# A change to a kernel

A Trainium2 kernel in raw Bass. Each change is traced through the code before it is run; then its result is given, and at the end why.

## The inputs

From the reference program:

~~~python
D_MODEL = 1024
BATCH = 1
SEQ = 1024
DEPTH = 2
DEC_BATCH = 1
DEC_SEQ = 256
PAST_LEN = 128
GRID_W = 64
HD = 64
H_A = 4
Q_LORA = 256
KV_LORA = 128
NOPE_A = 64
ROPE_A = 32
V_A = 64
H_B = 4
DIL_PATTERNS = ((128, 1), (512, 4), (2048, 16))
N_BUCKETS = 32
MAX_DISTANCE = 1024
H_C = 8
KV_C = 2
D_MIX = H_A * V_A + H_B * HD + H_C * HD
IN_SIZES = (Q_LORA, KV_LORA, ROPE_A, H_B * HD, H_B * HD, H_B * HD, H_C * HD, KV_C * HD, KV_C * HD)
N_IN = sum(IN_SIZES)
D_FF = 2816
CONV_W = 3
Q_BLOCK = 128
ROPE_THETA = 10000.0
EPS = 1e-6
kernel_name = 'hybrid_parallel_encoder'
_drawn_inputs = setup_inputs
def setup_inputs(seed: int = 0) -> dict:
    key = jax.random.key(seed)
    ks = jax.random.split(key, 20)
    f32 = jnp.float32
    def nrm(k, shape, scale):
        return jax.random.normal(k, shape, f32) * scale
    def gain(k, shape):
        return 1.0 + 0.05 * jax.random.normal(k, shape, f32)
    return {
        'x_prompt': nrm(ks[0], (BATCH, SEQ, D_MODEL), 1.0),
        'x_sample': nrm(ks[1], (DEC_BATCH, DEC_SEQ, D_MODEL), 1.0),
        'rel_bias': nrm(ks[2], (N_BUCKETS, H_B), 0.5),
        'norm_mix_pre': gain(ks[3], (DEPTH, D_MODEL)),
        'norm_mix_post': gain(ks[4], (DEPTH, D_MODEL)),
        'w_in': nrm(ks[5], (DEPTH, D_MODEL, N_IN), D_MODEL ** -0.5),
        'q_lora_norm': gain(ks[6], (DEPTH, Q_LORA)),
        'w_uq': nrm(ks[7], (DEPTH, Q_LORA, H_A * (NOPE_A + ROPE_A)), Q_LORA ** -0.5),
        'kv_norm': gain(ks[8], (DEPTH, KV_LORA)),
        'w_ukv': nrm(ks[9], (DEPTH, KV_LORA, H_A * (NOPE_A + V_A)), KV_LORA ** -0.5),
        'c_q_norm': gain(ks[10], (DEPTH, HD)),
        'c_k_norm': gain(ks[11], (DEPTH, HD)),
        'w_out': nrm(ks[12], (DEPTH, D_MIX, D_MODEL), D_MIX ** -0.5),
        'norm_ffn_pre': gain(ks[13], (DEPTH, D_MODEL)),
        'norm_ffn_post': gain(ks[14], (DEPTH, D_MODEL)),
        'w_up': nrm(ks[15], (DEPTH, D_MODEL, 2 * D_FF), D_MODEL ** -0.5),
        'conv_w': nrm(ks[16], (DEPTH, CONV_W, 2 * D_FF), CONV_W ** -0.5),
        'conv_b': nrm(ks[17], (DEPTH, 2 * D_FF), 0.01),
        'w_down': nrm(ks[18], (DEPTH, D_FF, D_MODEL), D_FF ** -0.5),
    }
def setup_inputs(seed=0):
    import zlib
    import numpy as np
    out = dict(_drawn_inputs(seed))
    spreads = {}
    factors = {'conv_b': 4.592}
    for name, (base, spread) in spreads.items():
        noise = np.random.default_rng([zlib.crc32(name.encode()), seed]).standard_normal(out[name].shape)
        drawn = base * np.exp(spread * noise) if base else spread * noise
        out[name] = __import__('jax').numpy.asarray(drawn.astype(out[name].dtype))
    for name, factor in factors.items():
        out[name] = (out[name] * factor).astype(out[name].dtype)
    return out
~~~

## The kernel

This version passes the check below. Parts that the changes do not touch are left out, as marked.

~~~python
import math
from contextlib import ExitStack
import numpy as np
import concourse.bass as bass
from concourse import mybir
from concourse.alu_op_type import AluOpType as ALU
F32 = mybir.dt.float32
F32R = mybir.dt.float32r
ACT = mybir.ActivationFunctionType
AX = mybir.AxisListType
P = 128
D = 1024
DEPTH = 2
SEGS = ((0, 1024), (1024, 256))
T = 1280
BLOCKS = ((0, 512), (512, 512), (1024, 256))
KC = D // P
NT = T // P
H_A, H_B, H_C = 4, 4, 8
HEADS = H_A + H_B + H_C
D_FF = 2816
FF_PAIRS = D_FF // (2 * P)
EPS = 1e-6
MASKED = -1e30
N_DIST = 2048
# ... lines 26 to 38 stand in the diff
    pass
def place_buffers(nc, c):
    at = [(nc.sbuf_base + 31) // 32 * 32]
    def take(name, shape, dt=F32):
        t = nc.alloc_sbuf_tensor_at(name, shape, dt, offset=at[0])
        at[0] += 4 * int(np.prod(shape[1:]))
        at[0] = (at[0] + 31) // 32 * 32
        return t
    c.ident = take("ident", [P, P])
# ... lines 48 to 59 left out
    c.hh = take("hh", [P, KC, T], F32R)
    c.hl = take("hl", [P, KC, T], F32R)
    raw_at = at[0]
    c.raw = [take(f"raw{i}", [P, KC, P]) for i in range(2)]
# ... lines 64 to 77 left out
    at[0] = after_y
# ... lines 79 to 82 left out
    at[0] = cb_at + 4 * 4 * KC * P
# ... lines 84 to 92 left out
    at[0] = arena
    c.stage = [take(f"stage{i}", [P, T]) for i in range(3)]
# ... lines 95 to 98 left out
    c.pln = take("pln", [P, T])
    after_common = at[0]
    c.lat = [take(f"lat{i}", [P, T]) for i in range(3)]
    c.lath = take("lath", [P, 3, T], F32R)
    c.latl = take("latl", [P, 3, T], F32R)
    c.kv_raw = take("kv_raw", [P, 512])
    c.kv_hi, c.kv_lo = take("kv_hi", [P, 512], F32R), take("kv_lo", [P, 512], F32R)
    assert at[0] <= end
    at[0] = after_common
    c.rot = [take(f"rot{i}", [P, T]) for i in range(2)]
    c.st2 = [take(f"st2_{i}", [P, T]) for i in range(2)]
    projections_end = at[0]
    at[0] = raw_at
# ... lines 112 to 117 left out
    at[0] = arena
    k1_1, k2_1, q1_2 = take("k1_1", [P, T], F32R), take("k2_1", [P, T], F32R), take("q1_2", [P, T], F32R)
    c.q1 = [take("q1_0", [P, T], F32R), q1_1, q1_2]
    c.q2 = [take("q2_0", [P, T], F32R), q2_1, take("q2_2", [P, T], F32R)]
    c.k1 = [take("k1_0", [P, T], F32R), k1_1]
# ... lines 123 to 137 stand in the diff
    c.mw_hi += [take(f"mw_hi{n}", [P, KC, P], F32R) for n in range(2, KC)]
# ... lines 139 to 146 left out
    at[0] = cb_at
    c.acc_final = [take(f"acc_final{i}", [P, 512]) for i in range(2)]
    c.end_squares = [take(f"end_squares{i}", [P, 512]) for i in range(6)]
    at[0] = cb_at
# ... lines 151 to 158 left out
def bank(c, b, w=512, rows=slice(0, P), off=0):
    return c.ps[rows, b * 512 + off:b * 512 + off + w]
def end_phase(nc, sems):
    nums = [s.num for s in sems]
    nc.multi_engine_barrier(list(nc.engines), sems_to_clear=range(min(nums), max(nums) + 1))
def product(pe, out, pairs, after_chunk=None):
    for k, (wh, wl, xh, xl) in enumerate(pairs):
        pe.matmul(out, wh, xh, start=(k == 0), stop=False)
        pe.matmul(out, wh, xl, start=False, stop=False)
        last = pe.matmul(out, wl, xh, start=False, stop=(k == len(pairs) - 1))
        if after_chunk and k < len(pairs) - 1:
            after_chunk(k)
    return last
def project(pe, c, slot, half, after_block=None, after_chunk=None):
    for b, (t0, w) in enumerate(BLOCKS):
        last = product(pe, bank(c, 3 * half + b, w),
                       [(c.wh[slot][:, k, :], c.wl[slot][:, k, :], c.hh[:, k, t0:t0 + w], c.hl[:, k, t0:t0 + w])
                        for k in range(KC)], (lambda k: after_chunk(b, k)) if after_chunk else None)
        if after_block and b < 2:
            after_block(b)
    return last
# ... lines 180 to 185 left out
def take_input(nc, c):
# ... lines 187 to 190 left out
    TURN_BANKS = (6, 7, 2, 5)
    GROUPS = [(256 * j, (0, 0, 1, 1, 2)[j], 256 * (j % 2) if j < 4 else 0) for j in range(5)]
# ... lines 193 to 211 left out
        raw_arrived = [sem("raw_arrived0"), sem("raw_arrived1")]
        stored, line_stored = sem("stored"), sem("line_stored")
# ... lines 214 to 221 left out
        w_hi, w_lo, unit_done = sem("w_hi"), sem("w_lo"), sem("unit_done")
# ... lines 223 to 481 left out
LOW_ON_DVE = (1, 4, 6)
# ... lines 483 to 492 stand in the diff
ROW_TILES = ((0, 4), (8, 10), (4, 8))
# ... lines 494 to 501 left out
    col = (i * 2 + unit // 2) * P + (unit % 2) * D_FF
    return c.w_up[bass.ds(L, 1), :, bass.ds(col, P)].rearrange("a (k p) n -> p (a k) n", p=P)
def load_weights(sp, c, n, dst, src, raw_arrived, w_lo, ready=0):
# ... lines 505 to 507 left out
def split_hi(act, c, n, raw_arrived, w_used, w_hi, part=lambda t: t[:], arrivals=None, ready=0, done=0):
# ... lines 509 to 513 left out
def split_lo(pool, c, n, w_hi, w_lo, part=lambda t: t[:], ready=0):
    pool.wait_ge(w_hi, n + 1 - ready)
    pool.tensor_tensor(part(c.wl[n % 2]), part(c.raw[n % 2]), part(c.wh[n % 2]).bitcast(F32), ALU.subtract).then_inc(w_lo, 1)
def latent_projections(nc, c, L):
    HQ, HV = 96, 128
    def query_part(t):
# ... lines 520 to 526 stand in the diff
        q_arrived, kv_arrived, head_arrived = sem("q_arrived"), sem("kv_arrived"), [sem("head_arrived0"), sem("head_arrived1")]
        q_hi, q_lo, kv_hi, kv_lo = sem("query_w_hi"), sem("query_w_lo"), sem("key_w_hi"), sem("key_w_lo")
        head_hi, head_lo = sem("head_w_hi"), sem("head_w_lo")
        w_used, first_copied = sem("w_used"), sem("first_copied")
        tables, unit_done, evacuated, squared = sem("tables"), sem("unit_done"), sem("evacuated"), sem("squared")
        aux_done, aux_read_act, aux_read_dve = sem("aux_done"), sem("aux_read_act"), sem("aux_read_dve")
        root, normed, lat_hi, lat_lo = sem("root"), sem("normed"), sem("lat_hi"), sem("lat_lo")
        cos_done, roped = sem("cos_done"), sem("roped")
        stored = [sem(f"stored{i}") for i in range(3)]
        with nc.Block() as block:
            @block.sync
            def _(sp):
# ... lines 539 to 551 left out
                sp.dma_start(c.raw[0][:], head_unit(c, L, 0)).then_inc(head_arrived[0], 16)
                sp.wait_ge(roped, 1)
# ... lines 554 to 564 stand in the diff
            def _(pe):
                def aux(x, lhs_rhs, rows, w):
# ... lines 567 to 588 left out
                for j, (unit, col, chunks, row) in enumerate(outs):
# ... lines 590 to 600 left out
                    if j == 0:
                        pe.wait_ge(evacuated, 3)
                        for b, (t0, w) in enumerate(BLOCKS):
                            aux(6 + b, [(c.perm_a[0:32, 0:32], c.stage[0][0:32, t0:t0 + w])], slice(0, 32), w)
                    if j == 1:
# ... lines 606 to 611 stand in the diff
                    t0, w = BLOCKS[b]
# ... lines 613 to 637 left out
                act.wait_ge(w_used, 2)
                act.activation(c.stage[0][0:32, :], unit_psum(c, 1, rows=slice(0, 32)), ACT.Copy).then_inc(evacuated, 1)
# ... lines 640 to 646 stand in the diff
                        act.wait_ge(stored[j % 3], 16 * (j // 3))
                    act.activation(c.stage[j % 3][:], unit_psum(c, m % 2), ACT.Copy).then_inc(evacuated, 1)
                    if j in (1, 3):
# ... lines 650 to 655 stand in the diff
                pool.tensor_tensor(c.kv_lo[:], c.kv_raw[:], c.kv_hi[:].bitcast(F32), ALU.subtract).then_inc(kv_lo, 1)
                pool.wait_ge(q_hi, 1)
# ... lines 658 to 669 left out
            def _(dve):
# ... lines 671 to 698 left out
                dve.wait_ge(roped, 1)
                rope(9, slice(0, P), 1, 1)
# ... lines 701 to 710 stand in the diff
        raw_arrived = [sem("raw_arrived0"), sem("raw_arrived1")]
        w_hi, w_lo, w_used = sem("w_hi"), sem("w_lo"), sem("w_used")
        tables, evacuated, squared, unit_sum, turned = sem("tables"), sem("evacuated"), sem("squared"), sem("unit_sum"), [sem("turned0"), sem("turned1")]
        sum_read, turn_read, root, cos_done, added, roped = (sem("sum_read"), sem("turn_read"), sem("root"), sem("cos_done"),
                                                             sem("added"), sem("roped"))
        stored, head0 = [sem(f"stored{i}") for i in range(3)], sem("head0")
# ... lines 717 to 726 stand in the diff
                    if n in ROPED:
# ... lines 728 to 735 stand in the diff
                    if r >= 2:
                        sp.wait_ge(roped, r - 1)
# ... lines 738 to 744 stand in the diff
                    if n >= 4:
                        store(n - 4)
                sp.wait_ge(c.q_hi, 3)
# ... lines 748 to 762 stand in the diff
            def _(pe):
# ... lines 764 to 770 left out
                def first_maximum(j):
                    qt, k0, w, kb = MAXES[j]
                    if j == 0:
                        pe.wait_ge(sum_read, 3 * len(ROPED))
                    pe.wait_ge(c.q_hi, qt // 4 + 1)
                    pe.wait_ge(c.k_hi, kb + 1)
                    if j >= 2:
# ... lines 778 to 810 stand in the diff
                        pe.wait_ge(evacuated, n - 1)
                    if n - 1 in ROPED:
# ... lines 813 to 819 stand in the diff
                def roots(n, blocks):
                    r = n - ROPED[0]
# ... lines 822 to 830 left out
                def first_high(b):
                    t0, w = BLOCKS[b]
                    if b == 0:
                        act.wait_ge(head0, 16 * 5)
                        act.wait_ge(roped, len(ROPED))
                    act.activation(c.q1[0][0:96, t0:t0 + w], c.rq[0:96, t0:t0 + w], ACT.Copy).then_inc(c.q_hi, 1)
                    act.activation(c.k1[0][0:96, t0:t0 + w], c.rk[0:96, t0:t0 + w], ACT.Copy).then_inc(c.k_hi, 1)
                def first_row(r):
                    act.wait_ge(c.row_turned, r + 1)
                    t0, t1 = (x * P for x in ROW_TILES[r])
                    act.activation(c.q1[0][96:97, t0:t1], bank(c, 6 + r % 2, t1 - t0, slice(0, 1)), ACT.Copy).then_inc(c.row_copied, 1)
# ... lines 842 to 855 stand in the diff
                        act.activation(c.psq[n % 2][:], unit_psum(c, n % 2), ACT.Square).then_inc(squared, 1)
                        g = G_CK if rows[n] == KC_ROW else G_CQ
                        act.activation(c.stage[n % 3][:], unit_psum(c, n % 2), ACT.Identity, scale=c.gain[:, g:g + 1]).then_inc(evacuated, 1)
                    else:
# ... lines 860 to 870 stand in the diff
                for n in range(UNITS):
                    if n + 2 < UNITS:
                        split_lo(pool, c, n + 2, w_hi, w_lo, ready=2)
                    if n in ROPED:
                        pool.wait_ge(evacuated, n + 1)
# ... lines 876 to 881 stand in the diff
                                       ALU.subtract).then_inc(c.q_lo, 1)
# ... lines 883 to 892 left out
            def _(dve):
                def first_maximum(j):
                    qt, k0, w, kb = MAXES[j]
                    dve.wait_ge(c.max_scored, j + 1)
                    if qt < 8:
                        dve.tensor_reduce(c.mx[:, qt, kb:kb + 1], bank(c, 6 + j % 2, w), AX.X, ALU.max).then_inc(c.max_taken, 1)
                    else:
                        m0 = max_column(qt)
                        dve.tensor_reduce(c.m[:, m0:m0 + 1], bank(c, 6 + j % 2, w), AX.X, ALU.max, negate=True).then_inc(c.max_taken, 1)
                    if j in (7, 17):
                        r = j // 16
# ... lines 904 to 916 stand in the diff
                    r = n - ROPED[0]
# ... lines 918 to 925 left out
                    dve.tensor_tensor(c.stage[n % 3][:], rot[:], c.pr[:], ALU.mult).then_inc(roped, 1)
# ... lines 927 to 934 stand in the diff
    STEPS = []
# ... lines 936 to 943 left out
    SIDE, ST, OB = 0, 2, 5
# ... lines 945 to 951 left out
    def kv(h):
        return h % 2 if h < 8 else (h - 8) // 4
    def new_kv(h):
        return 0 <= h <= 8 or h == 12
    def kv_count(h):
        return sum(new_kv(i) for i in range(h + 1))
    def max_lead(h):
        return 13 if h < 4 or h == 8 else 12 if h < 8 else 14
    def side_work(h, i):
        work = []
        if 0 < h < HEADS and i < NM - max_lead(h):
# ... lines 963 to 970 stand in the diff
            work.append(("row", h + 1, (i - 15) // 2))
        return work
    side_order = [item for g in range(G_TOTAL) for item in side_work(*divmod(g, NS))]
    side_bank = {item: SIDE + n % 2 for n, item in enumerate(side_order)}
# ... lines 975 to 977 left out
    def out_block(o):
        q0, w = STEPS[LAST[o % 3]][1:3]
        r0 = 64 * (o // 3 % 2)
        return q0, w, slice(r0, r0 + 64)
    with ExitStack() as ex:
# ... lines 983 to 989 stand in the diff
        scored, exp_done, p_low, pv_done = sem("scored"), sem("exp_done"), sem("p_low"), sem("pv_done")
        ln_done, rden_done, scaled, out_hi, out_lo = sem("ln_done"), sem("rden_done"), sem("scaled"), sem("out_hi"), sem("out_lo")
        def side_read(item):
# ... lines 993 to 1005 stand in the diff
                    sp.wait_ge(q_hi, 3 * h)
                    sp.wait_ge(q_lo, 3 * h)
# ... lines 1008 to 1018 left out
                    if kind(h) != "A" and n > 4:
                        sp.wait_ge(k_hi_low, 3 * (n - 4))
# ... lines 1021 to 1029 stand in the diff
                        if h > 4:
                            sp.wait_ge(table_lo, 2 * (h - 4))
                        for i in range(2):
# ... lines 1033 to 1040 stand in the diff
                sp.wait_ge(weights, 32)
            @block.tensor
            def _(pe):
# ... lines 1044 to 1074 left out
                def values(g):
                    h, i = divmod(g, NS)
                    block, q0, w, kt, first, last = STEPS[i]
# ... lines 1078 to 1084 stand in the diff
                    pe.matmul(out[0:VL_COLS, :], c.vl[kv(h)][:, kt, :], c.ph[g % RING][:, 0:w], start=False, stop=False)
                    pe.wait_ge(p_low, g + 1)
                    pe.matmul(out, c.vh[kv(h)][:, kt, :], c.pl[g % RING][:, 0:w], start=False, stop=last).then_inc(pv_done, 1)
                def max_scores(h, j, b):
# ... lines 1089 to 1101 left out
                    mm = pe.matmul(out, c.q1[h % 3][0:r, qt * P:qt * P + P], keys, start=True, stop=kind(h) != "B")
                    if kind(h) == "B":
# ... lines 1104 to 1115 stand in the diff
                    else:
                        pe.wait_ge(max_ready, 2 * h + r // 2 + 1)
# ... lines 1118 to 1122 left out
                for g in range(G_TOTAL + PV_LAG):
                    if 0 <= g < G_TOTAL:
                        scores(g)
                    for item in side_work(*divmod(g, NS)):
                        if n >= 2:
                            pe.wait_ge(*side_read(side_order[n - 2]))
# ... lines 1129 to 1136 stand in the diff
                    if g >= PV_LAG:
                        values(g - PV_LAG)
            @block.scalar
            def _(act):
                act.preload_act_table_set(LOG_SET)
                def split_k(h, b):
                    t0, w = BLOCKS[b]
# ... lines 1144 to 1150 stand in the diff
                        act.activation(c.k1[kv(h)][0:96, t0:t0 + w], c.rk[0:96, t0:t0 + w], ACT.Copy).then_inc(k_hi, 1)
# ... lines 1152 to 1191 left out
            def _(pool):
# ... lines 1193 to 1234 left out
                def split_output(o):
# ... lines 1236 to 1240 left out
                    pool.tensor_tensor(c.hl[rows, o // 6, q0:q0 + w], c.ot[o % 2][rows, 0:w], c.hh[rows, o // 6, q0:q0 + w].bitcast(F32),
# ... lines 1242 to 1248 stand in the diff
                    pool.memset(c.vh[slot][:, :, 64:P].bitcast(F32), 1.0).then_inc(consts, 1)
                    pool.memset(c.vl[slot][:, :, 64:VL_COLS].bitcast(F32), 0.0).then_inc(consts, 1)
# ... lines 1251 to 1267 left out
            def _(dve):
                def take_max(h, j, b):
# ... lines 1270 to 1280 left out
                    if j in (7, 17):
                        r = j // 16
                        dve.wait_ge(max_taken, NM * h + j + 1)
                        if h >= 1:
# ... lines 1285 to 1300 stand in the diff
                    if o >= 2:
# ... lines 1302 to 1304 left out
                for g in range(G_END):
                    h, i = divmod(g, NS)
                    if i == 1 and h + 1 in (4, 5):
                        dve.wait_ge(scored, NS * h)
                        dve.memset(c.k2[kv(h + 1)][64:65, :].bitcast(F32), 1.0).then_inc(consts, 1)
# ... lines 1310 to 1317 stand in the diff
                        if g >= RING:
                            dve.wait_ge(pv_done, g - RING + 1)
                        dve.tensor_tensor(c.pl[g % RING][:, 0:w], bank(c, ST + g % 3, w), c.ph[g % RING][:, 0:w].bitcast(F32),
# ... lines 1321 to 1327 stand in the diff
    ADD_ON_DVE = (2, 4, 6)
    OUT_BANKS = (1, 2, 4, 5)
# ... lines 1330 to 1345 left out
        raw_arrived = [sem("raw_arrived0"), sem("raw_arrived1")]
        w_hi, w_lo, unit_done, evacuated, squared, acc_added = (sem("w_hi"), sem("w_lo"), sem("unit_done"), sem("evacuated"),
                                                                sem("squared"), sem("acc_added"))
        summed, logged, root = sem("summed"), sem("logged"), sem("root")
        x_in = [sem(f"x_in{b}") for b in range(3)]
        scaled, added_pool, added_dve, stored = sem("scaled"), sem("added_pool"), sem("added_dve"), sem("stored")
# ... lines 1352 to 1371 left out
                def store(b):
                    t0, w = BLOCKS[b]
                    for k in range(KC):
                        wait_added(sp, b, k)
                        sp.dma_start(c.s_x[:, k, t0:t0 + w], y_chunk(b, k)).then_inc(stored, 16)
# ... lines 1377 to 1496 left out
                def take(n, b):
                    evacuate(n, b)
                    square(n, b)
# ... lines 1500 to 1695 left out
def gated_mlp(nc, c, L, final):
    DOWN_BANKS = [3, 4, 5, 6, 7] * 4 + [3, 4, 6, 7]
    TAIL_BANKS = [6, 7, 0, 1, 2, 3, 4, 5] + ([0, 1, 2, 3, 0, 1, 2, 3] + [0, 1, 2, 3, 0, 1, 2, 3] if final else
                                             [0, 1, 2, 3, 4, 5, 1, 2] + [4, 5, 1, 2, 4, 5, 1, 2])
    TURN_BANKS = [7, 4, 5, 7, 4, 5, 7, 4, 5, 0, 1, 2, 3] + [7, 4, 5, 0, 1, 2, 3]
# ... lines 1701 to 1703 left out
    ADDED_SQUARES = 5 if final else KC
# ... lines 1705 to 1708 left out
    with ExitStack() as ex:
        def sem(name):
            return ex.enter_context(nc.semaphore(name))
        raw_arrived = [sem("raw_arrived0"), sem("raw_arrived1")]
        w_hi, w_lo, w_used = sem("w_hi"), sem("w_lo"), sem("w_used")
# ... lines 1714 to 1717 left out
        summed, logged, root, scaled, added, stored = (sem("summed"), sem("logged"), sem("root"), sem("scaled"), sem("added"),
                                                       sem("stored"))
# ... lines 1720 to 1723 left out
        normed, hi_done, lo_pool, lo_dve, unit_done, params = (sem("normed"), sem("hi_done"), sem("lo_pool"), sem("lo_dve"),
                                                               sem("unit_done"), sem("params"))
# ... lines 1726 to 2335 left out
        end_phase(nc, raw_arrived + [w_hi, w_lo, w_used, centred, shifted, gelu_done, gated, act_hi, act_lo,
                                     down_done, down_added, cleared, left, act_lo1, last_done, squared, acc_added, summed, logged,
                                     root, scaled, added, stored] + x_in + x_out + [turned, copied_act, copied_dve, new_squared, new_part,
                                     new_logged, new_root, normed, hi_done, lo_pool, lo_dve, unit_done, params, added_dve])
# ... lines 2340 to 2345 stand in the diff
    c.heads_stored = nc.alloc_semaphore("heads_stored")
    c.q_raw = nc.alloc_semaphore("q_raw")
    c.k_raw = nc.alloc_semaphore("k_raw")
    c.v_raw = nc.alloc_semaphore("v_raw")
    c.consts = nc.alloc_semaphore("consts")
    c.q_hi = nc.alloc_semaphore("q_hi")
# ... lines 2352 to 2358 stand in the diff
    c.max_taken = nc.alloc_semaphore("max_taken")
    c.max_ready = nc.alloc_semaphore("max_ready")
# ... lines 2361 to 2419 left out
        return nc.dram_tensor(name, a.shape, mybir.dt.from_np(a.dtype), kind="ExternalInput").ap()
# ... lines 2421 to 2433 left out
~~~

## The check

Each version is built for the chip and then run in the instruction-level simulator with its race detector on. The run must end, and the outputs must be finite and agree with the reference within bounds. A version can fail by a data race, a semaphore race, a deadlock, NaN or inf, wrong values, a read of memory that it has not written, or a refusal by the build. The simulator fills memory that was never written with NaN and refuses most reads of bytes that still belong to an earlier tile. The race detector takes semaphore waits and drains, with what follows from them, as order. Queue order serves between TensorE's matmuls and transposes, except in the row-tile case below; on another engine it does not order a compute instruction's write after an earlier compute instruction's read, whatever the distance. It also counts as data races, when nothing orders them, two engines on one PSUM bank and 32-partition quadrant, reads included; two matmuls from different row tiles of one tiling mode into one bank and quadrant; and two Pool instructions in which different Q7 cores both read or both write the same 16 partitions, the cores being counted from each operand's start partition. A wait on an engine's compute instruction covers its earlier compute instructions. Most reads of SBUF or PSUM bytes last written under another tensor's name are refused, padding included.

## Change 1, to the kernel above

~~~diff
--- before.py
+++ after.py
@@ -26,13 +26,15 @@
 TOK = 4
 GW = 1920
 VL_COLS = 66
+V_COLS = 384
 LOG_SET = "natural_log_exp_and_others"
 ROW_WINDOW = 65
 ROW_PITCH = 72
-QAN, QAR, KAN, KAR, VA = 0, 256, 384, 640, 672
-QB, KB, VB = 928, 1184, 1440
-QC, KC_ROW, VC = 1696, 2208, 2336
-Z_ROWS = 2464
+QAN, QAR, KAN, KAR = 0, 256, 384, 640
+QB, KB = 672, 928
+QC, KC_ROW = 1184, 1696
+Z_ROWS = 1824
+VA, VB, VC, Z_COLS = 0, 256, 512, 640
 G_MIX_PRE, G_MIX_POST, G_FFN_PRE, G_FFN_POST, G_QL, G_KV, G_CQ, G_CK, N_GAINS = 0, 8, 16, 24, 32, 34, 35, 36, 37
 N_PARAMS = N_GAINS + 4 * (2 * D_FF // P)
 class Ctx:
@@ -123,15 +125,27 @@
     c.k2 = [take("k2_0", [P, T], F32R), k2_1]
     c.vh = [take(f"vh{i}", [P, NT, P], F32R) for i in range(2)]
     c.vl = [take(f"vl{i}", [P, NT, VL_COLS], F32R) for i in range(2)]
+    vl_end = at[0]
     at[0] = max(at[0], projections_end)
     c.rq = take("rq", [P, T])
     c.rk = take("rk", [P, T])
-    c.vt = take("vt", [P, T])
+    c.vt = take("vt", [P, NT, 64])
+    vt_end = at[0]
+    at[0] += 4 * 64 * NT
     c.ph = [take(f"ph{i}", [P, 512], F32R) for i in range(4)]
     c.pl = [take(f"pl{i}", [P, 512], F32R) for i in range(4)]
+    probabilities_end = at[0]
     c.mx = take("mx", [P, 8, 2])
     c.m = take("m", [P, 3 * ROW_PITCH])
     assert at[0] <= end, (at[0], end)
+    at[0] = vl_end
+    c.wv_lo = [take("wv_lo0", [P, 5, V_COLS], F32R)]
+    assert at[0] <= projections_end
+    at[0] = vt_end
+    c.wv_hi = take("wv_hi", [P, KC, V_COLS], F32R)
+    c.wv_lo.append(take("wv_lo1", [P, KC - 5, V_COLS], F32R))
+    c.v_last = take("v_last", [P, V_COLS])
+    assert at[0] <= probabilities_end
     at[0] = arena
     c.my = [take(f"my{i}", [P, KC, 512]) for i in range(2)]
     c.mw_hi, c.mw_lo = list(c.wh[0:2]), list(c.wl[0:2])
@@ -483,10 +497,16 @@
 def wait_low(pe, lo_pool, lo_dve, b):
     pe.wait_ge(lo_dve, (b + 1) * len(LOW_ON_DVE))
     pe.wait_ge(lo_pool, (b + 1) * (KC - len(LOW_ON_DVE)))
+def value_columns(c, col):
+    return c.s_v[:, col:col + 64].rearrange("(t p) n -> p t n", p=P)
+def split_head_values(dve, c, slot, n):
+    dve.tensor_copy(c.vh[slot][:, :, 0:64], c.vt[:]).then_inc(c.v_hi, 1)
+    dve.wait_ge(c.v_hi, n + 1)
+    dve.tensor_tensor(c.vl[slot][:, :, 0:64], c.vt[:], c.vh[slot][:, :, 0:64].bitcast(F32), ALU.subtract).then_inc(c.v_lo, 1)
 def w_in_chunk(c, L, col):
     return c.w_in[bass.ds(L, 1), :, col:col + P].rearrange("a (k p) n -> p (a k) n", p=P)
 HEAD_UNITS = [(QB, 416), (QB + P, 544), (QC, 1184), (QC + P, 1312), (QC + 2 * P, 1440), (QC + 3 * P, 1568), (KC_ROW, 1696),
-              (KB, 672), (KB + P, 800), (VB, 928), (VC, 1824), (VB + P, 1056)]
+              (KB, 672), (KB + P, 800), (None, 928), (None, 1056), (None, 1824)]
 MAXES = [(qt, 512 * kb, 512, kb) for qt in range(8) for kb in range(2)]
 MAXES[8:8] = [(8, 1024, 256, 2), (9, 1024, 256, 2)]
 NM = len(MAXES)
@@ -520,7 +540,10 @@
         return t[:].rearrange("p k n -> p (k n)")[:, 0:2 * H_A * HQ]
     wide = {4: (query_part(c.wh[0]), query_part(c.wl[0])), 5: (c.kv_hi[:], c.kv_lo[:])}
     outs = [(4, 0, (0, 1), QAR), (4, P, (0, 1), QAN), (4, 2 * P, (0, 1), QAN + P),
-            (5, 0, (2,), KAN), (5, P, (2,), KAN + P), (5, 2 * P, (2,), VA), (5, 3 * P, (2,), VA + P)]
+            (5, 0, (2,), KAN), (5, P, (2,), KAN + P)]
+    VALUE_BANKS = (3, 4, 5, 0, 1)
+    def value_stage(g):
+        return (c.pln, c.pln, c.lat[0], c.lat[0], c.lat[1])[g][:, 512 * (g % 2):512 * (g % 2) + 512]
     with ExitStack() as ex:
         def sem(name):
             return ex.enter_context(nc.semaphore(name))
@@ -554,11 +577,15 @@
                 sp.dma_start(c.s_z[KAR:KAR + 32, :], c.stage[0][0:32, :]).then_inc(stored[0], 16)
                 sp.wait_ge(roped, 2)
                 sp.dma_start(c.s_z[QAR:QAR + P, :], c.stage[1][:]).then_inc(stored[1], 16)
-                for j in range(2, 8):
+                for j in range(2, 6):
                     sp.wait_ge(evacuated, 3 + j)
                     row = outs[j - 1][3]
                     done = stored[j % 3] if j < 5 else c.latents_stored
                     sp.dma_start(c.s_z[row:row + P, :], c.stage[j % 3][:]).then_inc(done, 16)
+                for g in range(5):
+                    sp.wait_ge(evacuated, 9 + g)
+                    sp.dma_start(c.s_v[256 * g:256 * g + 256, VA:VA + 256].rearrange("(i p) n -> p i n", p=P),
+                                 value_stage(g).rearrange("p (i n) -> p i n", i=2)).then_inc(c.latents_stored, 16)
                 for i, count in enumerate((2, 2, 1)):
                     sp.wait_ge(stored[i], 16 * count)
             @block.tensor
@@ -606,6 +633,13 @@
                         pe.wait_ge(evacuated, 4)
                         for b, (t0, w) in enumerate(BLOCKS):
                             aux(9 + b, [(c.perm_a[:], c.stage[1][:, t0:t0 + w])], slice(0, P), w)
+                for g in range(5):
+                    pe.wait_ge(evacuated, 7 if g < 3 else 8)
+                    for i in range(2):
+                        ts = slice(256 * g + P * i, 256 * g + P * i + P)
+                        last = product(pe, bank(c, VALUE_BANKS[g], 256, off=256 * i),
+                                       [(c.lath[:, 2, ts], c.latl[:, 2, ts], c.kv_hi[:, 256:512], c.kv_lo[:, 256:512])])
+                    last.then_inc(unit_done, 1)
             @block.scalar
             def _(act):
                 def sums(x, b, width):
@@ -640,7 +674,7 @@
                 sums(5, 2, 128)
                 act.wait_ge(normed, 3)
                 act.activation(c.lath[:, 2, :], c.lat[2][:], ACT.Copy).then_inc(lat_hi, 1)
-                for j in range(1, 8):
+                for j in range(1, 6):
                     m = 3 + j
                     act.wait_ge(unit_done, j)
                     if j >= 3:
@@ -650,6 +684,9 @@
                         i = (1, None, 0)[j - 1]
                         act.wait_ge(head_arrived[i], 16)
                         act.activation(c.wh[i][:], c.raw[i][:], ACT.Copy).then_inc(head_hi, 1)
+                for g in range(5):
+                    act.wait_ge(unit_done, 6 + g)
+                    act.activation(value_stage(g), bank(c, VALUE_BANKS[g]), ACT.Copy).then_inc(evacuated, 1)
             @block.gpsimd
             def _(pool):
                 pool.wait_ge(kv_hi, 1)
@@ -701,10 +738,14 @@
         end_phase(nc, head_arrived + [q_arrived, kv_arrived, q_hi, q_lo, kv_hi, kv_lo, head_hi, head_lo, first_copied, w_used, tables, unit_done, evacuated, squared, aux_done, aux_read_act,
                                      aux_read_dve, root, normed, lat_hi, lat_lo, cos_done, roped] + stored)
 def head_projections(nc, c, L):
-    UNITS = 12
+    UNITS = 9
+    LOADS = 12
     rows = [row for row, _ in HEAD_UNITS]
     ROPED = range(2, 7)
-    FIRST_SIDE, TURN_VALUES, TURN_ROWS = 9, 10, 11
+    VALUE_BANKS = (3, 4, 5, 0, 1, 2)
+    MAXES_AT, ROWS_AT = range(6, 42, 2), (52, 56, 60)
+    def value_stage(t):
+        return c.v_last[:] if t == NT - 1 else c.stage[t // 3][:, V_COLS * (t % 3):V_COLS * (t % 3) + V_COLS]
     with ExitStack() as ex:
         def sem(name):
             return ex.enter_context(nc.semaphore(name))
@@ -717,10 +758,11 @@
         with nc.Block() as block:
             @block.sync
             def _(sp):
-                sp.wait_ge(c.latents_stored, 16 * 3)
+                sp.wait_ge(c.latents_stored, 16 * 6)
                 for dst, row, n in ((c.rq[0:64, :], QAN, 64), (c.rq[64:96, :], QAR, 32), (c.rk[0:64, :], KAN, 64),
-                                    (c.rk[64:96, :], KAR, 32), (c.vt[0:64, :], VA, 64)):
+                                    (c.rk[64:96, :], KAR, 32)):
                     sp.dma_start(dst, c.s_z[row:row + n, :]).then_inc(head0, 16)
+                sp.dma_start(c.vt[:], value_columns(c, VA)).then_inc(head0, 16)
                 sp.dma_start(c.cos[:], c.d_cos_c).then_inc(tables, 16)
                 sp.dma_start(c.sin[:], c.d_sin_c).then_inc(tables, 16)
                 def store(n):
@@ -728,8 +770,11 @@
                         sp.wait_ge(roped, n - ROPED[0] + 1)
                     else:
                         sp.wait_ge(evacuated, n + 1)
-                    done = stored[n % 3] if n < UNITS - 3 else c.heads_stored
-                    sp.dma_start(c.s_z[rows[n]:rows[n] + P, :], c.stage[n % 3][:]).then_inc(done, 16)
+                    sp.dma_start(c.s_z[rows[n]:rows[n] + P, :], c.stage[n % 3][:]).then_inc(stored[n % 3], 16)
+                def store_values(tiles):
+                    for t in tiles:
+                        sp.wait_ge(evacuated, UNITS + t + 1)
+                        sp.dma_start(c.s_v[t * P:t * P + P, VB:VB + V_COLS], value_stage(t)).then_inc(c.heads_stored, 16)
                 def turn(n):
                     r = n - ROPED[0]
                     sp.wait_ge(evacuated, n + 1)
@@ -738,7 +783,7 @@
                     for g in range(0, P, 16):
                         from_row = g + 16 if g % 32 == 0 else g - 16
                         sp.dma_start(c.rot[n % 2][g:g + 16, :], c.stage[n % 3][from_row:from_row + 16, :]).then_inc(turned[n % 2], 16)
-                for n in range(2, UNITS):
+                for n in range(2, LOADS):
                     if n - 4 in ROPED:
                         turn(n - 4)
                     load_weights(sp, c, n, c.raw[n % 2][:], head_unit(c, L, n), raw_arrived, w_lo, 2)
@@ -748,15 +793,14 @@
                 sp.wait_ge(c.q_lo, 3)
                 sp.dma_start(c.rq[0:64, :], c.s_z[QAN + 64:QAN + 128, :]).then_inc(c.q_raw, 16)
                 sp.dma_start(c.rq[64:96, :], c.s_z[QAR + 32:QAR + 64, :]).then_inc(c.q_raw, 16)
-                for n in range(UNITS - 4, UNITS - 2):
-                    store(n)
+                store(UNITS - 1)
                 sp.wait_ge(c.k_lo, 3)
                 sp.dma_start(c.rk[0:64, :], c.s_z[KAN + 64:KAN + 128, :]).then_inc(c.k_raw, 16)
                 sp.dma_start(c.rk[64:96, :], c.s_z[KAR:KAR + 32, :]).then_inc(c.k_raw, 16)
-                sp.wait_ge(c.v_turned, 2)
-                sp.dma_start(c.vt[0:64, :], c.s_z[VA + 64:VA + 128, :]).then_inc(c.v_raw, 16)
-                for n in range(UNITS - 2, UNITS):
-                    store(n)
+                store_values(range(5))
+                sp.wait_ge(c.v_lo, 1)
+                sp.dma_start(c.vt[:], value_columns(c, VA + 64)).then_inc(c.v_raw, 16)
+                store_values(range(5, NT))
                 for i in range(3):
                     sp.wait_ge(stored[i], 16 * 3)
             @block.tensor
@@ -778,33 +822,20 @@
                         pe.wait_ge(c.max_taken, j - 1)
                     pe.matmul(bank(c, 6 + j % 2, w), c.q1[0][0:96, qt * P:qt * P + P], c.k1[0][0:96, k0:k0 + w],
                               start=True, stop=True).then_inc(c.max_scored, 1)
-                def first_values(part):
-                    pe.wait_ge(head0, 16 * 5)
-                    pe.wait_ge(c.max_taken, NM - 1 + part)
-                    for t in (range(8) if part == 0 else range(8, 10)):
-                        mm = pe.transpose(bank(c, 6 + part, 64, off=(t % 8) * 64), c.vt[0:64, t * P:t * P + P], c.ident[0:64, 0:64])
-                    mm.then_inc(c.v_turned, 1)
                 def first_row(r):
                     pe.wait_ge(c.m_padded, 1)
                     pe.wait_ge(c.max_ready, 2)
-                    if r < 2:
-                        pe.wait_ge(c.v_lo, r + 1)
-                    else:
+                    if r == 2:
                         pe.wait_ge(c.row_copied, 1)
                     for k, qt in enumerate(range(*ROW_TILES[r])):
                         m0 = max_column(qt)
                         mm = pe.transpose(bank(c, 6 + r % 2, P, slice(0, ROW_WINDOW), off=k * P), c.m[:, m0:m0 + ROW_WINDOW], c.ident[:])
                     mm.then_inc(c.row_turned, 1)
-                def side(n, b, k):
-                    x = KC * b + k
-                    if n == FIRST_SIDE and x >= 6 and x % 2 == 0:
-                        first_maximum((x - 6) // 2)
-                    elif n == TURN_VALUES and x < 18 and x % 2 == 0:
-                        first_maximum(9 + x // 2)
-                    elif n == TURN_VALUES and x in (20, 22):
-                        first_values((x - 20) // 2)
-                    elif n == TURN_ROWS and x in (4, 8, 12):
-                        first_row((x - 4) // 4)
+                def side(x):
+                    if x in MAXES_AT:
+                        first_maximum(MAXES_AT.index(x))
+                    elif x in ROWS_AT:
+                        first_row(ROWS_AT.index(x))
                 for n in range(UNITS):
                     if n >= 2:
                         pe.wait_ge(w_lo, n - 1)
@@ -813,7 +844,14 @@
                         project(pe, c, n % 2, n % 2, lambda b: norm(n - 1, b)).then_inc(w_used, 1)
                         norm(n - 1, 2)
                     else:
-                        project(pe, c, n % 2, n % 2, after_chunk=(lambda b, k: side(n, b, k)) if n >= FIRST_SIDE else None).then_inc(w_used, 1)
+                        project(pe, c, n % 2, n % 2).then_inc(w_used, 1)
+                pe.wait_ge(w_lo, LOADS - 2)
+                for t in range(NT):
+                    pe.wait_ge(evacuated, UNITS - 1 if t < 3 else UNITS if t < 6 else UNITS + t - 5)
+                    ts = slice(t * P, t * P + P)
+                    product(pe, bank(c, VALUE_BANKS[t % 6], V_COLS),
+                            [(c.hh[:, k, ts], c.hl[:, k, ts], c.wv_hi[:, k, :], c.wv_lo[k // 5][:, k % 5, :]) for k in range(KC)],
+                            lambda k: side(KC * t + k)).then_inc(w_used, 1)
             @block.scalar
             def _(act):
                 act.preload_act_table_set(LOG_SET)
@@ -842,14 +880,11 @@
                 for n in range(UNITS):
                     if n - 1 in ROPED:
                         roots(n - 1, (0, 1))
-                    if n == TURN_ROWS:
-                        for r in range(3):
-                            first_row(r)
                     act.wait_ge(w_used, n + 1)
                     if n >= 3:
                         act.wait_ge(stored[n % 3], 16 * (n // 3))
                     elif n == 0:
-                        act.wait_ge(c.latents_stored, 16 * 3)
+                        act.wait_ge(c.latents_stored, 16 * 6)
                     if n in ROPED:
                         if n >= ROPED[2]:
                             act.wait_ge(unit_sum, 3 * (n - ROPED[1]))
@@ -860,11 +895,24 @@
                         act.activation(c.stage[n % 3][:], unit_psum(c, n % 2), ACT.Copy, scale=0.125 if n < 2 else 1.0).then_inc(evacuated, 1)
                     if n + 2 < UNITS:
                         split_hi(act, c, n + 2, raw_arrived, w_used, w_hi, ready=2)
+                    if n >= UNITS - 3:
+                        for u in ((0,), (1, 2), ())[n - UNITS + 3]:
+                            act.wait_ge(raw_arrived[(UNITS + u) % 2], 16 * ((UNITS + u) // 2))
+                            act.activation(c.wv_hi[:, :, u * P:u * P + P], c.raw[(UNITS + u) % 2][:], ACT.Copy).then_inc(w_hi, 1)
                     if n - 1 in ROPED:
                         roots(n - 1, (2,))
-                    if n == FIRST_SIDE - 1:
-                        for b in range(3):
-                            first_high(b)
+                for b in range(3):
+                    first_high(b)
+                for t in range(NT):
+                    if t == 6:
+                        first_row(0)
+                    if t == 7:
+                        first_row(1)
+                        first_row(2)
+                    act.wait_ge(w_used, UNITS + t + 1)
+                    if t in (0, 3, 6):
+                        act.wait_ge(stored[t // 3], 16 * 3)
+                    act.activation(value_stage(t), bank(c, VALUE_BANKS[t % 6], V_COLS), ACT.Copy).then_inc(evacuated, 1)
             @block.gpsimd
             def _(pool):
                 pool.wait_ge(tables, 32)
@@ -876,6 +924,15 @@
                         if n >= ROPED[2]:
                             pool.wait_ge(roped, n - ROPED[1])
                         pool.tensor_tensor(c.st2[n % 2][:], c.stage[n % 3][:], c.cos[:], ALU.mult).then_inc(cos_done, 1)
+                    if n >= UNITS - 3:
+                        for u in ((0,), (1, 2), ())[n - UNITS + 3]:
+                            cols = slice(u * P, u * P + P)
+                            raw = c.raw[(UNITS + u) % 2]
+                            pool.wait_ge(w_hi, UNITS + u - 1)
+                            pool.wait_ge(roped, len(ROPED))
+                            pool.tensor_tensor(c.wv_lo[0][:, :, cols], raw[:, 0:5, :], c.wv_hi[:, 0:5, cols].bitcast(F32), ALU.subtract)
+                            pool.tensor_tensor(c.wv_lo[1][:, :, cols], raw[:, 5:KC, :], c.wv_hi[:, 5:KC, cols].bitcast(F32),
+                                               ALU.subtract).then_inc(w_lo, 1)
                 for b, (t0, w) in enumerate(BLOCKS):
                     pool.wait_ge(c.q_hi, b + 1)
                     pool.tensor_tensor(c.q2[0][0:96, t0:t0 + w], c.rq[0:96, t0:t0 + w], c.q1[0][0:96, t0:t0 + w].bitcast(F32),
@@ -904,13 +961,6 @@
                         dve.wait_ge(c.max_taken, j + 1)
                         m0 = max_column(4 * r)
                         dve.tensor_reduce(c.m[:, m0:m0 + 4], c.mx[:, 4 * r:4 * r + 4, :], AX.X, ALU.max, negate=True).then_inc(c.max_ready, 1)
-                def first_values(part):
-                    tiles, nt = (slice(0, 8), 8) if part == 0 else (slice(8, 10), 2)
-                    src = bank(c, 6 + part, 64 * nt).rearrange("p (t v) -> p t v", v=64)
-                    dve.wait_ge(c.v_turned, part + 1)
-                    dve.tensor_copy(c.vh[0][:, tiles, 0:64], src).then_inc(c.v_hi, 1)
-                    dve.wait_ge(c.v_hi, part + 1)
-                    dve.tensor_tensor(c.vl[0][:, tiles, 0:64], src, c.vh[0][:, tiles, 0:64].bitcast(F32), ALU.subtract).then_inc(c.v_lo, 1)
                 dve.memset(c.m[:], 0.0).then_inc(c.m_padded, 1)
                 dve.wait_ge(tables, 32)
                 for n in ROPED:
@@ -927,8 +977,8 @@
                 dve.wait_ge(c.m_padded, 1)
                 for j in range(NM):
                     first_maximum(j)
-                for part in range(2):
-                    first_values(part)
+                dve.wait_ge(head0, 16 * 5)
+                split_head_values(dve, c, 0, 0)
         end_phase(nc, raw_arrived + [w_hi, w_lo, w_used, tables, evacuated, squared, unit_sum, sum_read, turn_read,
                                      root, cos_done, added, roped, head0] + stored + turned)
 def attention(nc, c, L):
@@ -963,8 +1013,6 @@
             work.append(("max", h, max_lead(h) + i))
         if 0 < h + 1 < HEADS and i >= NS - max_lead(h + 1):
             work.append(("max", h + 1, i - (NS - max_lead(h + 1))))
-        if i in (3, 11) and h >= 0 and new_kv(h + 1):
-            work.append(("values", h + 1, (i - 3) // 8))
         if i == 7 and 0 < h < HEADS:
             work.append(("row", h, 2))
         if i in (15, 17) and 0 < h + 1 < HEADS:
@@ -983,7 +1031,7 @@
         def sem(name):
             return ex.enter_context(nc.semaphore(name))
         q_raw, k_raw, v_raw, consts, q_hi, k_hi, q_lo, k_lo = c.q_raw, c.k_raw, c.v_raw, c.consts, c.q_hi, c.k_hi, c.q_lo, c.k_lo
-        v_turned, v_hi, v_lo, max_scored, max_taken, max_ready = c.v_turned, c.v_hi, c.v_lo, c.max_scored, c.max_taken, c.max_ready
+        v_hi, v_lo, max_scored, max_taken, max_ready = c.v_hi, c.v_lo, c.max_scored, c.max_taken, c.max_ready
         row_turned, row_copied, m_padded = c.row_turned, c.row_copied, c.m_padded
         table_raw, k_hi_low, table_hi, table_lo = sem("table_raw"), sem("k_hi_low"), sem("table_hi"), sem("table_lo")
         weights = sem("weights")
@@ -993,13 +1041,11 @@
             what, h, j = item
             if what == "max":
                 return max_taken, NM * h + j + 1
-            if what == "values":
-                return v_lo, 2 * (kv_count(h) - 1) + j + 1
             return row_copied, 3 * h + j + 1
         with nc.Block() as block:
             @block.sync
             def _(sp):
-                sp.wait_ge(c.heads_stored, 16 * 3)
+                sp.wait_ge(c.heads_stored, 16 * NT)
                 for h in range(1, HEADS):
                     if h == 1:
                         continue
@@ -1021,9 +1067,9 @@
                     if kind(h) == "A":
                         sp.dma_start(c.rk[0:64, :], c.s_z[KAN + 64 * h:KAN + 64 * h + 64, :]).then_inc(k_raw, 16)
                         sp.dma_start(c.rk[64:96, :], c.s_z[KAR:KAR + 32, :]).then_inc(k_raw, 16)
-                        vrow = VA + 64 * h
+                        column = VA + 64 * h
                     else:
-                        krow, vrow = (KB + 64 * (h - 4), VB + 64 * (h - 4)) if h < 8 else (KC_ROW + 64 * kv(h), VC + 64 * kv(h))
+                        krow, column = (KB + 64 * (h - 4), VB + 64 * (h - 4)) if h < 8 else (KC_ROW + 64 * kv(h), VC + 64 * kv(h))
                         for half in range(2):
                             sp.dma_start(c.rk[64 * half:64 * half + 64, :], c.s_z[krow:krow + 64, :]).then_inc(k_raw, 16)
                     if kind(h) == "B":
@@ -1033,8 +1079,8 @@
                             src = bass.AP(tensor=c.s_line.tensor, offset=(h - 4) * N_DIST + i * GW // 2,
                                           ap=[[1, P], [1, GW // 2]])
                             sp.dma_start(c.graw[i][:], src).then_inc(table_raw, 16)
-                    sp.wait_ge(v_turned, 2 * n)
-                    sp.dma_start(c.vt[0:64, :], c.s_z[vrow:vrow + 64, :]).then_inc(v_raw, 16)
+                    sp.wait_ge(v_lo, n)
+                    sp.dma_start(c.vt[:], value_columns(c, column)).then_inc(v_raw, 16)
                 sp.wait_ge(scored, NS * 14)
                 for i in range(2):
                     sp.dma_start(c.raw[i][:], out_unit(c, L, i)).then_inc(weights, 16)
@@ -1078,7 +1124,7 @@
                     if first and h >= 1:
                         pe.wait_ge(scaled, 3 * (h - 1) + block + 1)
                     if i == 0:
-                        pe.wait_ge(v_lo, 2 * kv_count(h))
+                        pe.wait_ge(v_lo, kv_count(h))
                     out = bank(c, OB + block, w)
                     pe.wait_ge(exp_done, 2 * g + 1)
                     pe.matmul(out, c.vh[kv(h)][:, kt, :], c.ph[g % RING][:, 0:w], start=first, stop=False)
@@ -1104,12 +1150,6 @@
                         x0 = 1024 + qt * P - k0 - w
                         mm = pe.matmul(out, c.ident_r[:], c.gh[h % 2][:, x0:x0 + w], start=False, stop=True)
                     mm.then_inc(max_scored, 1)
-                def turn_values(h, part, b):
-                    if h >= 1:
-                        pe.wait_ge(v_raw, 16 * (kv_count(h) - 1))
-                    for t in (range(8) if part == 0 else range(8, 10)):
-                        mm = pe.transpose(bank(c, b, 64, off=(t % 8) * 64), c.vt[0:64, t * P:t * P + P], c.ident[0:64, 0:64])
-                    mm.then_inc(v_turned, 1)
                 def turn_row(h, r, b):
                     if r == 1:
                         pe.wait_ge(max_taken, NM * h + 10)
@@ -1129,8 +1169,6 @@
                         what, h, j = item
                         if what == "max":
                             max_scores(h, j, side_bank[item])
-                        elif what == "values":
-                            turn_values(h, j, side_bank[item])
                         else:
                             turn_row(h, j, side_bank[item])
                         n += 1
@@ -1144,7 +1182,7 @@
                     if h >= 1:
                         act.wait_ge(k_raw, 32 * (kv_count(h) - 1))
                     if h == 1 and b == 0:
-                        act.wait_ge(c.heads_stored, 16 * 3)
+                        act.wait_ge(c.heads_stored, 16 * NT)
                     if h >= 2:
                         act.wait_ge(scored, NS * (h - 1))
                     if kind(h) == "A":
@@ -1242,7 +1280,7 @@
                                        ALU.subtract).then_inc(out_lo, 1)
                 def stationary_constants(slot):
                     if slot == 1:
-                        pool.wait_ge(c.heads_stored, 16 * 3)
+                        pool.wait_ge(c.heads_stored, 16 * NT)
                     settle((96, 97), consts, 3 * slot + 1)
                     pool.memset(c.k1[slot][96:97, :].bitcast(F32), 1.0).then_inc(consts, 1)
                     settle((0, P), consts, 3 * slot + 3)
@@ -1285,16 +1323,11 @@
                             dve.wait_ge(row_turned, 3 * (h - 1) + 2 * r + 1)
                         m0 = max_column(4 * r)
                         dve.tensor_reduce(c.m[:, m0:m0 + 4], c.mx[:, 4 * r:4 * r + 4, :], AX.X, ALU.max, negate=True).then_inc(max_ready, 1)
-                def split_values(h, part, b):
-                    n = kv_count(h) - 1
-                    tiles, nt = (slice(0, 8), 8) if part == 0 else (slice(8, 10), 2)
-                    src = bank(c, b, 64 * nt).rearrange("p (t v) -> p t v", v=64)
-                    dve.wait_ge(v_turned, 2 * n + part + 1)
+                def split_values(h):
+                    dve.wait_ge(v_raw, 16 * (kv_count(h) - 1))
                     if h >= 2:
                         dve.wait_ge(pv_done, NS * (h - 1))
-                    dve.tensor_copy(c.vh[kv(h)][:, tiles, 0:64], src).then_inc(v_hi, 1)
-                    dve.wait_ge(v_hi, 2 * n + part + 1)
-                    dve.tensor_tensor(c.vl[kv(h)][:, tiles, 0:64], src, c.vh[kv(h)][:, tiles, 0:64].bitcast(F32), ALU.subtract).then_inc(v_lo, 1)
+                    split_head_values(dve, c, kv(h), kv_count(h) - 1)
                 def scale_output(o):
                     q0, w, rows = out_block(o)
                     dve.wait_ge(rden_done, o + 1)
@@ -1310,8 +1343,6 @@
                     for what, head, j in side_work(*divmod(g + 1, NS)):
                         if what == "max":
                             take_max(head, j, side_bank[what, head, j])
-                        elif what == "values":
-                            split_values(head, j, side_bank[what, head, j])
                     if 0 <= g < G_TOTAL:
                         w = STEPS[i][2]
                         dve.wait_ge(exp_done, 2 * g + 2)
@@ -1321,7 +1352,9 @@
                                           ALU.subtract).then_inc(p_low, 1)
                     for o in ended(g, PV_LAG + 2):
                         scale_output(o)
-        end_phase(nc, [c.latents_stored, c.heads_stored, q_raw, k_raw, v_raw, table_raw, consts, q_hi, k_hi, k_hi_low, q_lo, k_lo, table_hi, table_lo, v_turned, v_hi,
+                    if i == 9 and new_kv(h + 1):
+                        split_values(h + 1)
+        end_phase(nc, [c.latents_stored, c.heads_stored, q_raw, k_raw, v_raw, table_raw, consts, q_hi, k_hi, k_hi_low, q_lo, k_lo, table_hi, table_lo, v_hi,
                        v_lo, max_scored, max_taken, max_ready, row_turned, row_copied, scored, exp_done, p_low, m_padded,
                        pv_done, ln_done, rden_done, scaled, out_hi, out_lo, weights])
 def project_and_normalise(nc, c, L):
@@ -2340,6 +2373,7 @@
 def encoder(nc, c):
     c.s_x = nc.dram_tensor("residual", (P, KC, T), F32, kind="Internal").ap()
     c.s_z = nc.dram_tensor("heads", (Z_ROWS, T), F32, kind="Internal").ap()
+    c.s_v = nc.dram_tensor("values", (T, Z_COLS), F32, kind="Internal").ap()
     c.s_line = nc.dram_tensor("distance_lines", (H_B, N_DIST), F32, kind="Internal").ap()
     place_buffers(nc, c)
     c.latents_stored = nc.alloc_semaphore("latents_stored")
@@ -2352,7 +2386,6 @@
     c.k_hi = nc.alloc_semaphore("k_hi")
     c.q_lo = nc.alloc_semaphore("q_lo")
     c.k_lo = nc.alloc_semaphore("k_lo")
-    c.v_turned = nc.alloc_semaphore("v_turned")
     c.v_hi = nc.alloc_semaphore("v_hi")
     c.v_lo = nc.alloc_semaphore("v_lo")
     c.max_scored = nc.alloc_semaphore("max_scored")
~~~

### Trace

1. Hunks in order.
 - Constants: `Z_ROWS` becomes 1824, and the values move to columns of a new DRAM tensor, `VA, VB, VC, Z_COLS = 0, 256, 512, 640`.
 - `place_buffers`: `vt` becomes [P, NT, 64]; `wv_lo0` goes in at `vl_end`; `wv_hi`, `wv_lo1`, `v_last` go over `ph`/`pl`.
 - Helpers `value_columns` and `split_head_values`; HEAD_UNITS ends with three value loads.
 - `latent_projections`: five outs instead of seven, then five value groups in banks 3, 4, 5, 0, 1, staged in `pln`, `lat[0]`, `lat[1]`.
 - `head_projections`: UNITS 9, LOADS 12; sp stores and loads, PE value tiles, ACT `wv_hi` splits, Pool `wv_lo` splits, DVE head-0 values.
 - `attention`: the transposes of values go; `split_values(h)` runs from `vt`; counts of `v_lo` and `heads_stored` change.
 - `encoder`: `s_v` is added and `v_turned` removed.

2. Layout. QAN 256 rows, QAR 128, KAN 256, KAR 32 end at 672; QB and KB end at 1184, QC at 1696, KC_ROW at 1824 = `Z_ROWS`. The value columns are 256 + 256 + 128 = 640. After `vt_end`, there are 2560 + 8·2048 = 18944 bytes; the new tensors take 12288 + 4608 + 1536 = 18432. They fit. `wv_lo0` takes 7680 bytes under `projections_end`, so it lies over `st2` bytes, and its first writer must follow the last rope read. The Pool line `pool.wait_ge(roped, len(ROPED))` gives that order. It is also a new dependency, to be followed in step 6.

3. Latent values. ACT's j = 1..5 takes `evacuated` from 4 to 8, with `unit_psum` half m % 2. j = 4 (m = 7) frees banks 3-5 at count 7, and j = 5 frees banks 0-2 at 8. The PE waits `7 if g < 3 else 8`, which matches banks 3, 4, 5 then 0, 1. The two groups in a bank use columns 0-255 and 256-511, one finished before the next starts; the second start clears bits and not data, as the Trainium skill's PSUM page states, so the first result survives. Does ACT overwrite `pln` while earlier work still reads it? At j = 4 ACT waits `stored[1]` at 16, which follows sp's `roped` wait for 2, so both ropes are past. `lat[0]` and `lat[1]` have been split before the PE products that ACT waits on. Stores to `latents_stored`: j = 5 plus five groups = 6, which is `16 * 6`. `stored` counts are KAR and j = 3; QAR and j = 4; j = 2: (2, 2, 1). These agree.

4. Weight counts in the head phase. Units 2..8 give seven `w_hi`, then u = 0, 1, 2 give 8, 9, 10; Pool waits `UNITS + u - 1` = 8, 9, 10. `w_lo` is one per unit, so u = 2 reaches 10 = `LOADS - 2`. Arrivals in `raw[1]` come from loads 3, 5, 7, 9, 11, so u = 0 waits 64 (load 9) and u = 2 waits 80 (load 11). In `raw[0]`, u = 1 waits 80, which is load 10. The numbers are consistent; the order on the queues remains to be run.

5. ACT by hand, with ROPED = 2..6 and the new block at `n >= UNITS - 3`, i.e. n = 6, 7, 8, taking `((0,), (1, 2), ())`.
 - n = 6: evacuates unit 6 (`evacuated` 7), splits unit 8, then u = 0. Load 9 needs sp past `turn(5)` (`evacuated` 6) and store(4) (`roped` 3), which needs roots of unit 4, finished in n = 5. It arrives. Then `roots(5, (2,))`.
 - n = 7: `roots(6, (0, 1))`, evacuation of unit 7, no `split_hi` because 9 < 9 is false. Then u = 1 and u = 2, and only after them `roots(n - 1, (2,))`, that is `roots(6, (2,))`.
 For u = 1, load 10 follows `turn(6)` (`evacuated` 7, `roped` 3) and load 9; sp's store(5) before it wants `roped` 4, whose roots of unit 5 were completed at the end of n = 6. It arrives.
 For u = 2, `act.wait_ge(raw_arrived[1], 80)` needs load 11.

6. When does sp issue load 11? The loop body runs turn, `load_weights`, then `if n >= 4: store(n - 4)`. At n = 10 that is `store(6)`, and 6 is in ROPED, so `sp.wait_ge(roped, n - ROPED[0] + 1)` waits for `roped` 5. Load 11 stands behind it on the sp queue.
 A second path says the same: load 11 overwrites `raw[1]`, which Pool's u = 0 subtraction reads, and that subtraction waits `pool.wait_ge(roped, len(ROPED))`, again 5. The wait inside `load_weights` is left out, but the first path does not need it.

7. What gives `roped` 5? DVE's `dve.tensor_tensor(c.stage[n % 3][:], rot[:], c.pr[:], ALU.mult).then_inc(roped, 1)` for n = 6 reads all T columns of `c.pr`. The bodies of `roots` and the DVE lines before that product are left out. The printed shape is plain, though: `roots(n, blocks)` runs on ACT per block, the third block holds columns 1024-1279, and the product covers it. So unit 6's product requires ACT's `roots(6, (2,))`.
 The cycle is: ACT at u = 2 waits for load 11; load 11 waits behind `store(6)` for `roped` 5; `roped` 5 waits for `roots(6, (2,))`; that is behind u = 2 on ACT's in-order queue. The skill's PSUM page says the ScalarE queue is strict FIFO, so ACT cannot step past the wait.
 Could another producer break it? Every load on `raw[1]` before 11 is counted in step 4: four arrivals, 64, short of 80. Nothing else printed raises that semaphore. The finding holds on every schedule.

8. Was this order harmless before? The old code at n = 7 only split unit 9 there, whose load 9 does not stand behind `store(6)`; unit 11 was split at n = 9, after `roots(6, (2,))`. Pulling u = 2 into n = 7 is what makes the loop.

9. Remaining places, briefly. `heads_stored` takes ten stores = `16 * NT`. `stored` gets three per slot, 48, as waited. DVE's `split_head_values` waits `head0` at 80, five DMAs. In attention, one `v_lo` per new value head matches `kv_count(h)`, and sp's `v_lo` ≥ n before reloading `vt` covers both reads. No earlier fault shows here.

10. Weighing: layout, latent values and counts close. The stop in head projections at ACT n = 7, u = 2, is met in the first layer on any schedule and precedes any output. The only unseen part is how DVE waits for `roots`; lacking that wait, the product would race instead. The forecast is a deadlock.

Verdict before the run: it deadlocks (chance of passing: 4 in 100).

### Result

The version deadlocked.

~~~text
DeadlockException: Deadlock detected!
simulate(): machine quiescent with 9 timeline(s) still parked — deadlock:
  Core 0: DVE waits for ACT, ACT waits for SP, SP waits for DVE.
  The program has branches, so an instruction said to be still to come may never run.
  Core 0: DVE is stuck at I-3022 (TensorTensor, kernel.py:976): root (Sem192) is 14 and must be >= 15. ACT I-2879 (Activation, kernel.py:868) would add 1, but comes 3 instructions after I-2874, where ACT is stuck.
  Core 0: ACT is stuck at I-2874 (Activation, kernel.py:901): raw_arrived1 (Sem180) is 64 and must be >= 80. SP I-1665 (DMACopy, kernel.py:527) would add 16, but comes 1 instruction after I-1663, where SP is stuck.
  Core 0: SP is stuck at I-1663 (DMACopy, kernel.py:773): roped (Sem195) is 4 and must be >= 5. DVE I-3022 (TensorTensor, kernel.py:976) would add 1, but DVE is stuck at it.
  Core 0: PL is stuck at I-2952 (TensorTensor, kernel.py:933): roped (Sem195) is 4 and must be >= 5. DVE I-3022 (TensorTensor, kernel.py:976) would add 1, but DVE is stuck at it.
  Core 0: PE is stuck at I-2410 (EventSemaphore, just before kernel.py:180): w_lo (Sem182) is 7 and must be >= 10. PL I-2953 (TensorTensor, kernel.py:934) would add 1, but comes 1 instruction after I-2952, where PL is stuck; 2 more instructions would add to it.
~~~

## Trying a fix

Steps 5 to 7 found this cycle: ACT at I-2874 needs `raw_arrived1` 80 (is 64), SP at I-1663 and DVE at I-3022 need `roped` 5 and `root` 15. A repair can put `roots(6, (2,))` before u = 2; moving u = 2 to n = 8 does.

~~~diff
--- before.py
+++ after.py
@@ -897,5 +897,5 @@
                         split_hi(act, c, n + 2, raw_arrived, w_used, w_hi, ready=2)
                     if n >= UNITS - 3:
-                        for u in ((0,), (1, 2), ())[n - UNITS + 3]:
+                        for u in ((0,), (1,), (2,))[n - UNITS + 3]:
                             act.wait_ge(raw_arrived[(UNITS + u) % 2], 16 * ((UNITS + u) // 2))
                             act.activation(c.wv_hi[:, :, u * P:u * P + P], c.raw[(UNITS + u) % 2][:], ACT.Copy).then_inc(w_hi, 1)
~~~

At n = 7 ACT now waits only for load 10, which precedes `store(6)`, then runs the last root block; `roped` reaches 5 and load 11 can arrive. The `w_hi` order stays 8, 9, 10, so Pool's waits hold. The main risk is hidden: `v_last` lies under `pl[3]`, which DVE writes in attention, and the order after the `heads_stored` transfer rests partly on left-out lines. A pass remains more likely. Chance of passing: 80 in 100.

The patched version passed the check.

The run confirms that the cycle is gone and reports no race on the bytes that `v_last` shares with `pl[3]`; the patched version was not run on a chip. The patch cures the fault and keeps the whole change. It gives up taking u = 2 before unit 8's evacuation on ACT. The code shows another place: the last root block could stand before the value splits within a trip.

## Why change 1 failed

A wait on an in-order queue must not stand ahead of work that its own producer needs. Before the change, ACT took the last load only after the last root block.

A chip would hang too: the waits are semaphore waits in the code, and the Trainium skill's PSUM page states that the ScalarE queue is strict FIFO. Not run on a chip.

The trace in hindsight. The forecast was right, and by the reported cause. Steps 5 to 7 decided it, and they hold.

Step 7 rested on left-out DVE and `roots` lines; the message settles that doubt, since DVE's product for unit 6 itself waits for `root`. Step 6's second path, Pool's u = 0 behind `roped`, also agrees with where Pool is parked. The left-out `load_weights` wait was not needed. Step 9's counts for value tiles, `heads_stored` and `v_lo` are supported by the pass of the patched version, which leaves those lines as they were.

To carry over. When work is added on an in-order engine queue ahead of existing work, follow each new wait to its producer's queue, and check that neither that producer nor anything ahead of it needs, directly or through another engine, the work now standing behind the wait.
